# A change to a kernel

A Trainium2 kernel in Tile. Each change is traced through the code before it is run; then its result is given, and at the end why.

## The inputs

From the reference program:

~~~python
D_MODEL = 1024
BATCH = 1
SEQ = 256
DEPTH = 2
N_MIXERS = 2
N_ATTN_LAYERS = (DEPTH + 1) // 2
N_SSD_LAYERS = DEPTH // 2
MEM_LEN = 256
EPS = 1e-6
DA_HEAD_DIM = 64
DA_N_HEADS = D_MODEL // (2 * DA_HEAD_DIM)
DA_QK_WIDTH = DA_N_HEADS * 2 * DA_HEAD_DIM
DA_V_WIDTH = DA_N_HEADS * 2 * DA_HEAD_DIM
DA_IN_WIDTH = 2 * DA_QK_WIDTH + DA_V_WIDTH
Q_BLOCK = 128
ROPE_THETA = 10000.0
SSD_EXPAND = 2
SSD_D_INNER = SSD_EXPAND * D_MODEL
SSD_HEAD_DIM = 64
SSD_N_HEADS = SSD_D_INNER // SSD_HEAD_DIM
SSD_N_GROUPS = 8
SSD_HEADS_PER_GROUP = SSD_N_HEADS // SSD_N_GROUPS
SSD_D_STATE = 128
SSD_CONV_WIDTH = 4
SSD_CONV_DIM = SSD_D_INNER + 2 * SSD_N_GROUPS * SSD_D_STATE
SSD_IN_WIDTH = SSD_D_INNER + SSD_CONV_DIM + SSD_N_HEADS
SSD_CHUNK = 128
XA_N_HEADS = 4
XA_HEAD_DIM = D_MODEL // XA_N_HEADS
FFN_HIDDEN = 2816
kernel_name = "hybrid_diffattn_mamba2_macaron_memxattn"
~~~

The reference program's inputs, by name, type and shape:

~~~text
x: float32 [1, 256, 1024]
mem: float32 [1, 256, 1024]
positions: int32 [1, 256]
ffn1_norm: float32 [2, 1024]
ffn1_w_gate: float32 [2, 1024, 2816]
ffn1_w_up: float32 [2, 1024, 2816]
ffn1_w_down: float32 [2, 2816, 1024]
mix_norm: float32 [2, 1024]
da_w_in: float32 [1, 1024, 3072]
da_lambda_q1: float32 [1, 64]
da_lambda_k1: float32 [1, 64]
da_lambda_q2: float32 [1, 64]
da_lambda_k2: float32 [1, 64]
da_subln: float32 [1, 128]
da_w_out: float32 [1, 1024, 1024]
ssd_w_in: float32 [1, 1024, 6176]
ssd_conv_w: float32 [1, 4, 4096]
ssd_conv_b: float32 [1, 4096]
ssd_dt_bias: float32 [1, 32]
ssd_A_log: float32 [1, 32]
ssd_D: float32 [1, 32]
ssd_gnorm: float32 [1, 2048]
ssd_w_out: float32 [1, 2048, 1024]
xa_norm: float32 [2, 1024]
xa_mem_norm: float32 [2, 1024]
xa_w_q: float32 [2, 1024, 1024]
xa_w_kv: float32 [2, 1024, 2048]
xa_w_o: float32 [2, 1024, 1024]
ffn2_norm: float32 [2, 1024]
ffn2_w_gate: float32 [2, 1024, 2816]
ffn2_w_up: float32 [2, 1024, 2816]
ffn2_w_down: float32 [2, 2816, 1024]
final_norm: float32 [1024]
~~~

## The kernel

This version passes the check below. Parts that the changes do not touch are left out, as marked.

~~~python
from contextlib import ExitStack
import concourse.bass as bass
import concourse.tile as tile
from concourse import mybir
from concourse._compat import with_exitstack
F32 = mybir.dt.float32
F32R = mybir.dt.float32r
BF16 = mybir.dt.bfloat16
I32 = mybir.dt.int32
AF = mybir.ActivationFunctionType
ALU = mybir.AluOpType
AX = mybir.AxisListType
# ... lines 13 to 42 left out
def trunk(ctx, tc, a, out):
# ... lines 44 to 69 left out
    load_x(0)
    warm = slot("warm")
    nc.vector.memset(warm, 0.0)
    cst = const.tile([P, C_W - P], F32, name="cst")
    triu = cst[:, C_TRIU - P:C_TRIU]
    neghalf = const.tile([P, 16], F32, name="neghalf")
    nc.gpsimd.memset(neghalf, -0.5)
    class Pipe:
        def __init__(self):
            self.t = 0.0
            self.q = []
        def after(self, us, f):
            self.q.append((self.t + us, f))
        def pe(self, us):
            self.t += us
            while True:
                due = [e for e in self.q if e[0] <= self.t]
                if not due:
                    return
                self.run(min(due, key=lambda e: e[0]))
        def when(self, us, cond, f):
            self.after(us, lambda: f() if cond() else self.when(0.6, cond, f))
        def run(self, e):
            self.q.remove(e)
            e[1]()
        def need(self, lst, i):
            while i >= len(lst) or lst[i] is None:
                e = min(self.q, key=lambda e: e[0])
                self.t = max(self.t, e[0])
                self.run(e)
            return lst[i]
    pipe = Pipe()
    units = []
    written = []
    class W:
        def __init__(self, src, k0, nk, c0, n):
            self.src, self.k0, self.nk, self.c0, self.n = src, k0, nk, c0, n
            self.t = None
        def load(self, k=None, nk=None):
            if k is None:
                if self.t is not None:
                    return
                k, nk = 0, self.nk
            if self.t is None:
                t = wp.tile([P, 2048], F32, name="w", tag="w")
                self.t = t[:, :self.nk * self.n].rearrange("p (k c) -> p k c", c=self.n)
            r0 = (self.k0 + k) * P
            nc.sync.dma_start(self.t[:, k:k + nk, :], self.src[r0:r0 + nk * P, self.c0:self.c0 + self.n]
                              .rearrange("(k p) c -> p k c", p=P))
    class Pair:
        def __init__(self, parts, k0):
            self.parts, self.k0 = parts, k0
            self.t = None
        def load(self):
            if self.t is not None:
                return
            self.t = wp.tile([P, 2048], F32, name="w", tag="w").rearrange("p (k c) -> p k c", c=512)
            o = 0
            for src, c0, n in self.parts:
                nc.sync.dma_start(self.t[:, :, o:o + n], src[self.k0 * P:(self.k0 + 4) * P, c0:c0 + n]
                                  .rearrange("(k p) c -> p k c", p=P))
                o += n
    class Sum:
        def __init__(self, l, r, into=None):
            self.l, self.r, self.into, self.k0 = l, r, into, 0
            self.t = None
        def load(self):
            if self.t is not None:
                return
            self.l.load()
            if self.into is None:
                self.r.load()
                self.t = wp.tile([P, 2048], F32, name="w", tag="w").rearrange("p (k c) -> p k c", c=512)
            else:
                self.t = self.l.t
            w = self.r
            if self.into == "dma":
                for k in (0, 2):
                    r0 = (w.k0 + k) * P
                    nc.gpsimd.dma_start(self.t[:, k:k + 2, :], w.src[r0:r0 + 2 * P, w.c0:w.c0 + w.n]
# ... lines 150 to 156 stand in the diff
            self.hi = None
        def split(self):
            if self.hi is not None:
                return
            hi = hp.tile([P, 1024], F32R, name="whi", tag="hi")
            lo = hp.tile([P, 1024], F32R, name="wlo", tag="lo")
            ncol = sum(n for _, _, n in self.parts)
            self.hi, self.lo = (t[:, :self.nk * ncol].rearrange("p (k c) -> p k c", c=ncol) for t in (hi, lo))
            o = 0
            for w, c0, n in self.parts:
                w.load()
                src = w.t[:, self.k0 - w.k0:self.k0 - w.k0 + self.nk, c0:c0 + n]
                hv = self.hi[:, :, o:o + n]
                nc.scalar.copy(hv, src)
                self.eng.tensor_tensor(self.lo[:, :, o:o + n], src, hv.bitcast(F32), op=ALU.subtract)
                o += n
    grans = []
    done = [0]
    def ready(n):
        while done[0] < min(len(grans), n):
            grans[done[0]].split()
            done[0] += 1
    def use(gr):
        for g in gr:
            ready(g.at + AHEAD + 1)
            yield g
    def run_units():
        for gs, _ in units:
            for g in gs:
                g.at = len(grans)
                grans.append(g)
        E = mybir.EngineType
        with tc.manual_schedule(engines={E.PE, E.DVE, E.Activation, E.SP}):
            begin(first_norm)
            for gs, f in units[:2]:
                f(*gs)
        for gs, f in units[2:written[0]]:
            f(*gs)
        with tc.manual_schedule(engines={E.PE}):
            for gs, f in units[written[0]:written[1]]:
                f(*gs)
        for gs, f in units[written[1]:]:
            f(*gs)
    def mm3(o, lh, ll, rh, rl, start, stop, onto=False):
        nc.tensor.matmul(o, lhsT=lh, rhs=rh, start=start, stop=False, skip_group_check=onto)
        nc.tensor.matmul(o, lhsT=lh, rhs=rl, start=False, stop=False, skip_group_check=onto)
        nc.tensor.matmul(o, lhsT=ll, rhs=rh, start=False, stop=stop, skip_group_check=onto)
    def proj(kind, src, c0, ncol, norm, name, fins, eng=None):
        nk = 2048 // ncol
        ws = [W(src, k, nk, c0, ncol) for k in range(0, KT, nk)]
        for i, fin in enumerate(fins):
            def run(*gr, fin=fin):
                ps = v2(acc(name))
                for g in use(gr):
                    for k in range(g.nk):
                        kt = g.k0 + k
                        xh, xl = pipe.need(norm.x, kt)
                        for j in range(2):
                            js = slice(j * P, (j + 1) * P)
                            flags = (kt == 0 and j == 0, kt == KT - 1 and j == 1)
                            if kind == "a":
                                mm3(ps[:, j, :], g.hi[:, k, js], g.lo[:, k, js], xh, xl, *flags)
                            else:
                                mm3(ps[:, j, :], xh[:, js], xl[:, js], g.hi[:, k, :], g.lo[:, k, :], *flags)
                        pipe.pe(0.72)
                fin(ps)
            units.append(([Gran(k, 4, (ws[k // nk], 256 * i, 256), eng=eng if k and not i else None) for k in (0, 4)], run))
    def columns(src, c0, norm, name, fins):
        ws = [W(src, k, 4, c0, 512) for k in (0, 4)]
        out = []
        for i, fin in enumerate(fins):
            box = []
            for k0 in (0, 4):
                def step(g, fin=fin, box=box):
                    if not box:
                        box.append(v2(acc(name)))
                    for k in range(g.nk):
                        kt = g.k0 + k
                        xh, xl = pipe.need(norm.x, kt)
                        for j in range(2):
                            js = slice(j * P, (j + 1) * P)
                            mm3(box[0][:, j, :], g.hi[:, k, js], g.lo[:, k, js], xh, xl,
                                kt == 0 and j == 0, kt == KT - 1 and j == 1)
                        pipe.pe(0.72)
                    if g.k0:
                        fin(box[0])
                out.append((Gran(k0, 4, (ws[k0 // 4], 256 * i, 256)), step))
        return out
    def wide(parts, norm, name, fin, eng=None, single=False):
        ws = [[W(src, k, 4, c0, n) for k in range(0, KT, 4)] for src, c0, n in parts]
        def run(*gr):
            ps = [acc(name) for _ in range(2)]
            for g in use(gr):
                for k in range(g.nk):
                    kt = g.k0 + k
                    xh, xl = pipe.need(norm.x, kt)
                    if single and kt < 4:
                        for i, (l, r) in enumerate(((xh, g.hi), (xl, g.hi), (xh, g.lo))):
                            for t in range(2):
                                nc.tensor.matmul(ps[t], lhsT=l[:, t * P:(t + 1) * P], rhs=r[:, k, :],
                                                 start=kt == 0 and i == 0, stop=False)
                        pipe.pe(1.36)
                        continue
                    for t in range(2):
                        ts = slice(t * P, (t + 1) * P)
                        mm3(ps[t], xh[:, ts], xl[:, ts], g.hi[:, k, :], g.lo[:, k, :], kt == 0, kt == KT - 1)
                        pipe.pe(0.68)
            fin(ps)
        cut = [(k, 1) for k in range(KT)] if single else ((0, 2), (2, 2), (4, 2), (6, 2))
        units.append(([Gran(k, nk, *((w[k // 4], 0, n) for w, (_, _, n) in zip(ws, parts)),
                            eng=eng if k in ((3, 5) if single else (6,)) else None) for k, nk in cut], run))
    def stream(parts, norm, name, fin):
        ws = [Pair(parts, k) for k in range(0, KT, 4)]
        ps = []
        def step(g):
            if not ps:
                ps.extend(acc(name) for _ in range(2))
            for k in range(g.nk):
                kt = g.k0 + k
                xh, xl = pipe.need(norm.x, kt)
                for t in range(2):
                    ts = slice(t * P, (t + 1) * P)
                    mm3(ps[t], xh[:, ts], xl[:, ts], g.hi[:, k, :], g.lo[:, k, :], kt == 0, kt == KT - 1)
                    pipe.pe(0.68)
            if kt == KT - 1:
# ... lines 282 to 294 stand in the diff
        def s(i):
            return lambda k: tuple(v[:, k * P:(k + 1) * P] for v in pipe.need(mix, i))
        plan = [(x1, s(0)), (b11, a(0, 0)), (b22, s(1)), (x2, s(2)), (b21, a(0, 1)), (x3, s(3)), (x4, a(1, 1))]
        out = []
        for i in order:
            w, lhs = plan[i]
            for k0 in (0, 2):
                def step(g, i=i, lhs=lhs, k0=k0):
                    if not k0:
                        banks[i] = banks[ONTO[i]] if i in ONTO else acc("seven")
                    for k in range(k0, k0 + 2):
                        lh, ll = lhs(k)
                        mm3(banks[i], lh, ll, g.hi[:, k - k0, :], g.lo[:, k - k0, :], k == 0 and i < 2, k == 3, onto=i in ONTO)
                        pipe.pe(0.68)
                    if k0:
                        for w in {0: (x2, x3), 3: (x4,)}.get(i, ()):
                            w.load()
                        after(i, banks)
                out.append((Gran(w.k0 + k0, 2, (w, 0, 512)), step))
        return out
    def share(hosts, s, counts):
        out, hosts = [], list(hosts)
        for i, n in enumerate(counts):
            out += hosts[:n] + s[2 * i:2 * i + 2]
            hosts = hosts[n:]
        return out + hosts
    def weave(steps):
        def run(*gr):
            for g, (_, f) in zip(use(gr), steps):
                f(g)
        units.append(([g for g, _ in steps], run))
    def down(src, half, ks, lhs, banks, first, last):
        def step(g):
            if not banks:
                banks.extend(acc("out") for _ in range(2))
            for k in range(g.nk):
                kt = g.k0 + k
                for t in range(2):
                    xh, xl = pipe.need(lhs, kt)
                    ts = slice(t * P, (t + 1) * P)
                    mm3(banks[t], xh[:, ts], xl[:, ts], g.hi[:, k, :], g.lo[:, k, :], kt == first, kt == end)
                    pipe.pe(0.68)
                if kt == end:
                    last(half, banks)
        end = ks[-1][0] + ks[-1][1] - 1 if last else -1
        return [(Gran(k, 2, (w, 0, 512)), step) for w in [W(src, k0, nk, half * 512, 512) for k0, nk in ks]
                for k in range(w.k0, w.k0 + w.nk, 2)]
    def out_b(src, nkt, lhs, fin, order, hooks={}):
        banks = [[], []]
        first, last = order[0], order[-1] + 3
        def run(*gr, half):
            if not banks[half]:
                banks[half] += [acc("out") for _ in range(2)]
            for g in use(gr):
                for k in range(g.nk):
                    kt = g.k0 + k
                    for t in range(2):
                        xh, xl = pipe.need(lhs, kt)
                        ts = slice(t * P, (t + 1) * P)
                        mm3(banks[half][t], xh[:, ts], xl[:, ts], g.hi[:, k, :], g.lo[:, k, :], kt == first, kt == last)
                        pipe.pe(0.68)
                    if kt == last:
                        fin(half, banks[half])
        for half, k0 in [(c, k) for k in order for c in range(2)]:
            if (half, k0) in hooks:
                units.append(([], hooks[half, k0]))
            w = W(src, k0, 4, half * 512, 512)
            for k in range(k0, k0 + 4, 2):
                units.append(([Gran(k, 2, (w, 0, 512))], lambda *gr, half=half: run(*gr, half=half)))
    def split_act(dst_hi, dst_lo, src, scale):
        if not isinstance(src, (list, tuple)):
            dst_hi, dst_lo, src, scale = [dst_hi], [dst_lo], [src], [scale]
        for h_, s_, c_ in zip(dst_hi, src, scale):
            nc.scalar.activation(h_, s_, AF.Copy, scale=c_)
        for h_, l_, s_, c_ in zip(dst_hi, dst_lo, src, scale):
            nc.vector.scalar_tensor_tensor(l_, s_, c_, h_.bitcast(F32), op0=ALU.mult, op1=ALU.subtract)
    def rpow(src, scale, n, name, eps=EPS):
        m = sm.tile([P, 16], F32, name="msq", tag="msq")
        nc.vector.tensor_scalar(m[:, :n], src, scale, eps, op0=ALU.mult, op1=ALU.add)
        c = sm.tile([P, 16], F32, name=name, tag=name)
        nc.gpsimd.tensor_tensor(c[:, :n], m[:, :n], neghalf[:, :n], op=ALU.pow)
        return c
    def combine(y, out, waits, pre=()):
# ... lines 378 to 380 left out
        def mix(i, l, r, op):
# ... lines 382 to 391 left out
        steps = [*pre, lambda: mix(0, part(1, 0), part(1, 1), ALU.subtract), lambda: cut(0),
                 lambda: mix(2, 0, part(0, 0), ALU.subtract), lambda: mix(1, 2, part(0, 1), ALU.add), lambda: cut(1),
                 lambda: cut(2), lambda: mix(3, part(0, 0), part(1, 0), ALU.subtract), lambda: cut(3)]
        for f, w in zip(steps, waits):
            pipe.after(w, f)
    class Norm:
# ... lines 398 to 407 left out
        def square(self, c):
# ... lines 409 to 412 left out
            if self.n == 2:
                s = sm.tile([P, 16], F32, name="nsum", tag="nsum")
                nc.vector.tensor_tensor(s[:, 0:2], self.ss[:, 0:2], self.ss[:, 2:4], op=ALU.add)
# ... lines 416 to 443 left out
        def blocks(self):
# ... lines 445 to 448 left out
            def full(p):
                for j in range(2):
                    xh, xl = self.x[2 * p + j]
                    nc.vector.tensor_tensor(v2(self.y[p])[:, j, :], xh.bitcast(F32), xl.bitcast(F32), op=ALU.add)
# ... lines 453 to 457 left out
        def add(self, c):
# ... lines 459 to 465 left out
    def upd(scale, norm):
        def fin(c, ps):
            for t in range(2):
                if scale == 1.0:
                    nc.vector.tensor_tensor(h[t][c], ps[t], h[t][c], op=ALU.add)
                else:
                    nc.vector.scalar_tensor_tensor(h[t][c], ps[t], scale, h[t][c], op0=ALU.mult, op1=ALU.add)
            norm.add(c)
        return fin
    cols0 = const.tile([P, KT + 1], F32, name="cols0")
    def begin(norm):
# ... lines 477 to 506 left out
        def second():
# ... lines 508 to 512 left out
        pipe.after(2.7, second)
# ... lines 514 to 560 left out
    def mem_prep():
# ... lines 562 to 566 left out
        nc.vector.tensor_tensor(mss[:, 4:6], mss[:, 0:2], mss[:, 2:4], op=ALU.add)
        nc.vector.tensor_scalar(mcol[:, 2:4], mss[:, 4:6], 1.0 / D, EPS, op0=ALU.mult, op1=ALU.add)
# ... lines 569 to 586 left out
    def lam_col():
# ... lines 588 to 590 left out
        nc.vector.tensor_reduce(lam[:, 0:2], pr, axis=AX.X, op=ALU.add)
# ... lines 592 to 597 left out
    def rope_tables():
# ... lines 599 to 610 left out
        for step in (2.0 ** 19, 2.0 ** 7, 2.0 ** -5):
            big = 1.5 * 2.0 ** 23 * step
            part = work("part", S)
            v.tensor_scalar(part, rest, big, big, op0=ALU.add, op1=ALU.subtract)
# ... lines 615 to 621 left out
            v.tensor_scalar(k, f, 12582912.0, 12582912.0, op0=ALU.add, op1=ALU.subtract)
            v.tensor_tensor(f, f, k, op=ALU.subtract)
            v.scalar_tensor_tensor(f, part, c2, f, op0=ALU.mult, op1=ALU.add)
            if first:
                v.scalar_tensor_tensor(tot, part, c3, f, op0=ALU.mult, op1=ALU.add)
                first = False
            else:
                v.scalar_tensor_tensor(f, part, c3, f, op0=ALU.mult, op1=ALU.add)
                v.tensor_tensor(tot, tot, f, op=ALU.add)
        v.scalar_tensor_tensor(tot, rest, 1.0 / TWO_PI, tot, op0=ALU.mult, op1=ALU.add)
        k = work("whole2", S)
        v.tensor_scalar(k, tot, 12582912.0, 12582912.0, op0=ALU.add, op1=ALU.subtract)
# ... lines 634 to 636 left out
        v.tensor_scalar(neg, neg, -1.0, 0.25, op0=ALU.mult, op1=ALU.add)
# ... lines 638 to 641 left out
    def ffn_hidden(nm, l, norm, fin, tail, extra=None):
# ... lines 643 to 650 left out
        def gate_fin(c):
            def fin(ps):
                if c == 0:
                    pipe.after(T["gate"], gated(c, ps, 512))
                else:
                    gated(c, ps, 512)()
            return fin
        def up_fin(c, o=0, n=512):
            def fin(ps):
                if o:
                    gated(c, ps, n)()
                us = box.pop(c)
                for t in range(2):
                    nc.vector.scalar_tensor_tensor(us[t][:, :n], ps[t][:, o:o + n], norm.col[:, t:t + 1], us[t][:, :n],
                                                   op0=ALU.mult, op1=ALU.mult)
                pipe.after(T["hid"], lambda: turn(c, us, n))
                extras(c)
            return fin
        def extras(c):
            for i in (2 * c, 2 * c + 1):
                if extra and i in extra:
                    extra[i]()
        def seven_fin(c):
            us, t = {}, {}
            def after(i, b):
                v = nc.vector
                def copy():
                    t[i] = work(f"p{i}")
                    nc.scalar.copy(t[i], b[i])
                def c12():
                    us[0] = t[3]
                    v.tensor_tensor(us[0], b[2], t[3], op=ALU.subtract)
                    nc.scalar.copy(b[2], t[1])
                    nc.scalar.activation(us[0], us[0], AF.Silu, scale=norm.col[:, 0:1])
                def c22():
                    us[1] = t[0]
                    v.tensor_tensor(t[0], t[0], b[5], op=ALU.subtract)
                    nc.scalar.activation(t[0], t[0], AF.Silu, scale=norm.col[:, 1:2])
                    if c == 4:
                        extras(6)
                def up(r):
                    v.scalar_tensor_tensor(us[r], b[i], norm.col[:, r:r + 1], us[r], op0=ALU.mult, op1=ALU.mult)
                    if r:
                        pipe.after(T["hid"], lambda: turn(c, [us[0], us[1]], 512))
                        extras(c)
                pipe.after(0.7, {0: copy, 1: copy, 3: copy, 2: c12, 5: c22, 4: lambda: up(0), 6: lambda: up(1)}[i])
            return after
        def turn(c, us, n):
            for i in range(0, n // P, 2):
                tp = v2(small_ps("htp"))
                for j in range(2):
                    for t in range(2):
                        nc.tensor.transpose(tp[:, j, t * P:(t + 1) * P], us[t][:, (i + j) * P:(i + j + 1) * P], ident)
                hi = v2(slot("hid_hi", F32R))
                lo = v2(slot("hid_lo", F32R))
                nc.scalar.copy(hi, tp)
                nc.vector.tensor_tensor(lo, tp, hi.bitcast(F32), op=ALU.subtract)
                for j in range(2):
                    hid[4 * c + i + j] = (hi[:, j, :], lo[:, j, :])
        wg, wu = a[nm + "_w_gate"][l], a[nm + "_w_up"][l]
        wide([(wg, 0, 512)], norm, "gate", gate_fin(0), **({} if units else dict(single=True, eng=nc.gpsimd)))
        c = HID // 512
        half = stream([(wg, c * 512, 256), (wu, c * 512, 256)], norm, "gateup", up_fin(c, 256, 256))
        five, six = [0, 1, 1, 1, 1, 0, 1], [1, 1, 1, 1, 1, 0, 1]
        if norm is first_norm:
            wide([(wu, 0, 512)], norm, "up", up_fin(0))
            n = half + stream([(wg, 512, 512)], norm, "gate", gate_fin(1)) + stream([(wu, 512, 512)], norm, "up", up_fin(1))
            counts = {2: [5, 1, 1, 1, 1, 1, 1], 3: [1, 1, 2, 1, 1, 1, 1], 4: [1, 1, 1, 1, 1, 1, 1]}
        else:
            n = stream([(wu, 0, 512)], norm, "up", up_fin(0)) + half
            counts = {1: six, 2: five, 3: six, 4: five}
        wd = a[nm + "_w_down"][l]
        def part(half, ps):
            def go():
                for t in range(2):
                    nc.vector.scalar_tensor_tensor(h[t][half], ps[t], 0.5, h[t][half], op0=ALU.mult, op1=ALU.add)
            pipe.after(0.7, go)
        d0 = down(wd, 0, [(0, 4), (20, 2), (4, 4), (8, 4), (12, 4), (16, 4)], hid, [], 0, fin)
        d1 = down(wd, 1, [(0, 4), (20, 2), (4, 4), (8, 4)], hid, [], 0, part)
        for i, j in ((0, 2), (2, 3), (3, 5), (5, 7)):
# ... lines 731 to 737 stand in the diff
        tail = tail(hid, wd)
        weave(steps + d0[7:9] + tail[:1] + d0[9:] + tail[1:])
    def ffn(nm, l, norm, nxt, extra=None):
        fin = upd(0.5, nxt)
        ffn_hidden(nm, l, norm, fin, lambda hid, wd: down(wd, 1, [(12, 4), (16, 4)], hid, [], 12, fin), extra)
    def diff_attention(norm, nxt, kv):
        w_in = a["da_w_in"][0]
        tab = {}
        qk = {}
        ats = {}
        ot = [None] * 8
        held = []
        def tables():
            t = const.tile([P, 6, 32], F32, name="cossinr")
            for i in range(2):
                nc.vector.tensor_scalar(t[:, i, :], cos[:, i, :], norm.col[:, i:i + 1], None, op0=ALU.mult)
                nc.vector.tensor_scalar(t[:, 2 + i, :], sin[:, i, :], norm.col[:, i:i + 1], None, op0=ALU.mult)
            nc.vector.tensor_scalar(t[:, 4:6, :], t[:, 2:4, :], -1.0, None, op0=ALU.mult)
            tab["t"] = t
        def rope(ps, key):
            b4 = [P, 8, 2, 32]
            r = "p (h x f) -> p h x f"
            rot = []
            for t in range(2):
                c, s, n = (tab["t"][:, i + t, :] for i in (0, 2, 4))
                x = ps[t].rearrange(r, x=2, f=32)
                t1, t2 = slot("rt1"), slot("rt2")
                nc.vector.tensor_tensor(t1.rearrange(r, x=2, f=32), x, c.unsqueeze(1).unsqueeze(1).broadcast_to(b4), op=ALU.mult)
                o = t2.rearrange(r, x=2, f=32)
                b3 = [P, 8, 32]
                nc.vector.tensor_tensor(o[:, :, 0, :], x[:, :, 1, :], n.unsqueeze(1).broadcast_to(b3), op=ALU.mult)
                nc.vector.tensor_tensor(o[:, :, 1, :], x[:, :, 0, :], s.unsqueeze(1).broadcast_to(b3), op=ALU.mult)
                nc.gpsimd.tensor_tensor(t1, t1, t2, op=ALU.add)
                rot.append(t1)
            def turn():
                for i in range(2):
                    tp = v2(small_ps("qkt"))
                    for j in range(2):
                        for t in range(2):
                            f = (2 * i + j) * P
                            nc.tensor.transpose(tp[:, j, t * P:(t + 1) * P], rot[t][:, f:f + P], ident)
                    q = v2(slot("qk"))
                    nc.scalar.copy(q, tp)
                    qk[key[0], 2 * key[1] + i] = q
                if key[0] == "k":
                    for i in range(4):
                        pipe.after(T["probs"][i], lambda i=i: probs(2 * key[1] + i // 2, i % 2))
            pipe.after(T["rot"], turn)
        def proj_fin(key):
            def fin(ps):
                if key == ("k", 1):
                    kv.fetch()
                if not tab:
                    def late():
                        tables()
                        rope(ps, key)
                    pipe.after(T["gate"], late)
                    return
                rope(ps, key)
            return fin
        def probs(c, j):
            q, k = qk["q", c], qk["k", c]
            st = sm.tile([P, 16], F32, name="st", tag="st")
            ps = []
            sc = [acc("sc") for _ in range(2)]
            rows = [slice(64 * b, 64 * b + 64) for b in range(2)]
            for b, r in enumerate(rows):
                nc.tensor.matmul(sc[b][:, 0:128], lhsT=q[r, j, 0:128], rhs=k[r, j, 0:128], start=True, stop=False)
            for b, r in enumerate(rows):
                nc.tensor.matmul(sc[b][:, 128:384], lhsT=q[r, j, 128:256], rhs=k[r, j, :], start=False, stop=False)
            for b in range(2):
                nc.tensor.matmul(sc[b].rearrange("p (i k) -> p i k", k=P)[:, 0:3:2, :], lhsT=id_bf, rhs=mask_bf,
                                 start=False, stop=True)
            for b in range(2):
                s = sc[b]
                nc.vector.tensor_reduce(st[:, 2 * b:2 * b + 1], s[:, 0:128], axis=AX.X, op=ALU.max, negate=True)
                nc.vector.tensor_reduce(st[:, 2 * b + 1:2 * b + 2], s[:, 128:384], axis=AX.X, op=ALU.max, negate=True)
                nc.vector.tensor_scalar(st[:, 4 + 2 * b:6 + 2 * b], st[:, 2 * b:2 * b + 2], 0.125, None, op0=ALU.mult)
                p = work("p", 384)
                nc.scalar.activation(p[:, 0:128], s[:, 0:128], AF.Exp, scale=0.125,
# ... lines 818 to 823 left out
            for qb, sl in ((0, slice(0, 128)), (1, slice(128, 384))):
                nc.vector.tensor_scalar(ps[0][:, sl], ps[0][:, sl], st[:, 12 + qb:13 + qb], None, op0=ALU.mult)
                nc.vector.scalar_tensor_tensor(ps[0][:, sl], ps[1][:, sl], st[:, 14 + qb:15 + qb], ps[0][:, sl],
                                               op0=ALU.mult, op1=ALU.add)
# ... lines 828 to 878 left out
        out_b(a["da_w_out"][0], KT, ot, upd(1.0, nxt), (0, 4), {(0, 0): kv.fetch, (0, 4): kv.mix})
# ... lines 880 to 885 left out
    class MemKV:
# ... lines 887 to 897 left out
        def mix(self):
# ... lines 899 to 931 left out
    def cross_attention(l, norm, kv, nxt):
# ... lines 933 to 1009 left out
        weave(share(q, seven((wkv, 1024), (wkv, 1536), kv.x, kv.s, mv_fin()), [2, 1, 1, 2, 1, 1, 0]))
        out_b(a["xa_w_o"][l], KT, ot, upd(1.0, nxt), (4, 0))
    def ssd(norm, nxt, kv):
# ... lines 1013 to 1048 left out
        def dt_steps(pd):
# ... lines 1050 to 1054 left out
            for t in range(2):
                v.tensor_tensor(xd[:, t, :], pd[t], dtb, op=ALU.add)
            v.scalar_tensor_tensor(u, xd, -1.0, xd, op0=ALU.mult, op1=ALU.min)
            tc.keep_in_program_order(nc.scalar.activation(nega, alog, AF.Exp))
            def second():
                nc.scalar.activation(u, u, AF.Exp)
                pipe.after(1.0, third)
            def third():
                v.tensor_scalar(s, u, 2.0, None, op0=ALU.add)
# ... lines 1064 to 1067 left out
                for c in (15, 13, 11, 9, 7, 5, 3):
                    v.scalar_tensor_tensor(dt, dt, 2.0 / c, s2, op0=ALU.add, op1=ALU.mult)
                v.scalar_tensor_tensor(dt, dt, 2.0, s, op0=ALU.add, op1=ALU.mult)
                v.scalar_tensor_tensor(dt, xd, 0.0, dt, op0=ALU.max, op1=ALU.add)
# ... lines 1072 to 1075 left out
            pipe.after(1.0, second)
# ... lines 1077 to 1114 left out
        def conv(ps, ch, name, wait):
# ... lines 1116 to 1124 left out
            def others(j):
                for k in (2, 1, 0):
                    d = 3 - k
                    v.scalar_tensor_tensor(o[:, j, d:], ps[:, j, :S - d], tap(k, j), o[:, j, d:],
                                           op0=ALU.mult, op1=ALU.add)
# ... lines 1130 to 1132 left out
        def silu2(dst, src, keep, eng):
            th = work("th")
            if isinstance(src, list):
                for t in range(2):
                    nc.scalar.activation(th[:, t * S:(t + 1) * S], src[t], AF.Tanh, scale=0.5)
                for t in range(2):
                    v.scalar_tensor_tensor(dst[:, t, :], th[:, t * S:(t + 1) * S], 1.0, src[t], op0=ALU.add, op1=ALU.mult)
            else:
                th = v2(th)
                nc.scalar.activation(th, src, AF.Tanh, scale=0.5)
                eng.scalar_tensor_tensor(dst, th, 1.0, keep, op0=ALU.add, op1=ALU.mult)
# ... lines 1144 to 1158 left out
        def group(g):
# ... lines 1160 to 1209 left out
            def inner():
# ... lines 1211 to 1218 left out
                def go():
# ... lines 1220 to 1222 left out
                    v.tensor_tensor(s["y"], py, s["xn"], op=ALU.add)
                    pipe.when(3.2, lambda: "zs" in s, state)
                pipe.after(evac, go)
            def state():
# ... lines 1227 to 1231 left out
                def gate():
                    yo = work("yo", S)
                    v.scalar_tensor_tensor(r4(yo), r4(pof), 0.5, b4(eacs[:, hs]), op0=ALU.mult, op1=ALU.mult)
                    v.tensor_tensor(y[:, 1, :], y[:, 1, :], yo, op=ALU.add)
# ... lines 1236 to 1284 left out
        out_b(a["ssd_w_out"][0], 16, yt, upd(1.0, nxt), (0, 4, 8, 12), {(1, 4): kv.fetch, (0, 8): kv.prep, (1, 8): kv.mix})
        written.append(len(units))
    def last(norm):
# ... lines 1288 to 1300 left out
        def evac(o, t, q):
            yv = y[t][q // 2][:, q % 2 * 256:q % 2 * 256 + 256]
            nc.vector.scalar_tensor_tensor(yv, o, 0.5, yv, op0=ALU.mult, op1=ALU.add)
# ... lines 1304 to 1306 left out
            if q == 2:
                nc.vector.tensor_reduce(fss[:, 8 + t:9 + t], fss[:, 4 * t:4 * t + 3], axis=AX.X, op=ALU.add)
                nc.vector.tensor_scalar(fss[:, 8 + t:9 + t], fss[:, 8 + t:9 + t], 1.0 / D, EPS,
                                        op0=ALU.mult, op1=ALU.add)
            rc = fss[:, 12 + t:13 + t]
            if q == 3:
                nc.vector.scalar_tensor_tensor(fss[:, 10 + t:11 + t], fss[:, 4 * t + 3:4 * t + 4], 1.0 / D,
                                               fss[:, 8 + t:9 + t], op0=ALU.mult, op1=ALU.add)
# ... lines 1315 to 1379 left out
    data = {nm: np.ascontiguousarray(p[nm]) for nm in _INS}
# ... lines 1381 to 1398 left out
def kernel(**inputs):
# ... lines 1400 to 1403 left out
    for nm, v in _pack(inputs).items():
        arrays[f"in_{nm}_dram"] = v
        aps[nm] = nc.dram_tensor(f"in_{nm}_dram", v.shape, mybir.dt.from_np(v.dtype), kind="ExternalInput").ap()
# ... lines 1407 to 1411 left out
~~~

## The check

Each version is built for the chip and then run in the instruction-level simulator with its race detector on. The run must end, and the outputs must be finite and agree with the reference within bounds. A version can fail by a data race, a semaphore race, a deadlock, NaN or inf, wrong values, a read of memory that it has not written, or a refusal by the build. The simulator fills memory that was never written with NaN and refuses most reads of bytes that still belong to an earlier tile. Tile gives a tile its slot at its first write; tiles of one tag take their slots in the order in which the code first writes them, while other ready work may be reordered; a deadlock over slots is found when the kernel is built. The race detector takes semaphore waits and drains, with what follows from them, as order. Queue order serves between TensorE's matmuls and transposes, except in the row-tile case below; on another engine it does not order a compute instruction's write after an earlier compute instruction's read, whatever the distance. It also counts as data races, when nothing orders them, two engines on one PSUM bank and 32-partition quadrant, reads included; two matmuls from different row tiles of one tiling mode into one bank and quadrant; and two Pool instructions in which different Q7 cores both read or both write the same 16 partitions, the cores being counted from each operand's start partition. A wait on an engine's compute instruction covers its earlier compute instructions. Most reads of SBUF or PSUM bytes last written under another tensor's name are refused, padding included.

## Change 1, to the kernel above

~~~diff
--- before.py
+++ after.py
@@ -150,7 +150,11 @@
                                         .rearrange("(k p) c -> p k c", p=P), accum_op=ALU.add)
             else:
                 w.load()
-                nc.vector.tensor_tensor(self.t, self.l.t, w.t, op=ALU.add)
+                if self.into != "pool":
+                    nc.vector.tensor_tensor(self.t, self.l.t, w.t, op=ALU.add)
+                    return
+                for k in range(4):
+                    nc.gpsimd.tensor_tensor(self.t[:, k, :], self.t[:, k, :], w.t[:, k, :], op=ALU.add)
     class Gran:
         def __init__(self, k0, nk, *parts, eng=None):
             self.k0, self.nk, self.parts, self.eng = k0, nk, parts, eng or nc.vector
@@ -282,13 +286,13 @@
                 fin(ps)
         return [(Gran(k, 2, (ws[k // 4], 0, 512)), step) for k in (0, 2, 4, 6)]
     ONTO = {2: 0, 4: 0, 3: 1, 5: 1, 6: 1}
-    def seven(b1, b2, x, mix, after, order=(0, 1, 2, 3, 5, 4, 6), second="dma"):
+    def seven(b1, b2, x, mix, after, order=(0, 1, 2, 3, 5, 4, 6), second="dma", third="dma"):
         b11, b21 = (W(b1[0], k, 4, b1[1], 512) for k in (0, 4))
         b12, b22 = (W(b2[0], k, 4, b2[1], 512) for k in (0, 4))
         x1 = Sum(b11, b12)
         x2 = Sum(x1, b22, second)
         x4 = Sum(x2, b21, "dma")
-        x3 = Sum(b12, b22, "dma")
+        x3 = Sum(b12, b22, third)
         banks = {}
         def a(t, h):
             return lambda k: tuple(v[:, t * P:(t + 1) * P] for v in pipe.need(x, 4 * h + k))
@@ -731,7 +735,8 @@
             n += d0[i:j] + d1[i:j]
         steps = []
         for c, k in counts.items():
-            s = seven((wu, c * 512), (wg, c * 512), norm.x, norm.s, seven_fin(c), (1, 0, 3, 2, 5, 4, 6), "dve")
+            s = seven((wu, c * 512), (wg, c * 512), norm.x, norm.s, seven_fin(c), (1, 0, 3, 2, 5, 4, 6), "dve",
+                      "pool")
             steps += share(n[:sum(k)], s, k)
             n = n[sum(k):]
         assert not n
~~~

### Trace

1. Hunks in order.
 - `Sum.load`, else branch: after `w.load()`, any `into` other than `"pool"` keeps the single VectorE add and returns. `"pool"` issues four GpSimd adds, `self.t[:, k, :] += w.t[:, k, :]`, k = 0..3, on two tiles of tag `w`.
 - `seven` signature: new last parameter `third="dma"`.
 - `x3 = Sum(b12, b22, third)` replaces the fixed `"dma"`.
 - The FFN call gains a trailing `"pool"`. No pool tag, PSUM bank or hand-written semaphore changes.

2. Argument binding. The FFN call passes (wu, c·512), (wg, c·512), `norm.x`, `norm.s`, `seven_fin(c)`, the order tuple, `"dve"`, `"pool"`. The parameters are b1, b2, x, mix, after, order, second, third, so `second="dve"` and `third="pool"`. The printed cross-attention call stops at `mv_fin()`, so it keeps both defaults at `"dma"`.

3. Which Sums take which branch?
 - x1 has `into` None. It loads l and r, takes a new `w` tile, reaches the else branch, and `None != "pool"` gives the old VectorE add.
 - x2 is `"dve"`: `self.t = self.l.t`, which is x1's tile, then the VectorE add and the return.
 - x4 is `"dma"` and takes the accumulating DMA branch, which is untouched.
 - x3 is `"pool"`: `self.t` is set to b12's tile before the branch. Nothing follows the loop in `load`, since `class Gran` comes next, so the early return skips nothing else.

4. Shapes and values. b12 is `W(b2[0], 0, 4, ...)` and b22 is `W(b2[0], 4, 4, ...)`. Each tile is [128, 2048] fp32 viewed as "p (k c)" with c = 512.
 - k = 0: b12 rows 0..127 plus b22 rows 512..639.
 - k = 2: rows 256..383 plus 768..895.
 - k = 3: rows 384..511 plus 896..1023.
 The removed DMA took rows `(w.k0 + k) * P` with w.k0 = 4 and k in (0, 2), two blocks each. That is the same pairing, and the four slices cover all 2048 columns. Both forms are one fp32 add per element, so the value of x3 stays b12 + b22.

5. Is b22's tile still pure b22 when Pool reads it? Its writer is `W.load`, a `nc.sync.dma_start` over k 0..3. x2 reads it as `w.t` and writes x1's tile. x4's DMA writes x2's tile, again x1's. The b22 `Gran` only reads, through `nc.scalar.copy(hv, src)` and the subtract. Nothing writes b22's tile after its load, so the operand is right.

6. Is b12 overwritten before x1 has used it? With order (1, 0, 3, 2, 5, 4, 6) the operands go b11, x1, x2, b22, x3, b21, x4. `ready` splits granules in list order, so x1's `load`, with its VectorE read of b12, is traced when x1's first granule is split. x3's `load` comes either from the i == 0, k0 == 2 step, `for w in {0: (x2, x3), ...}: w.load()`, or from an earlier look-ahead split of x3. That split still follows x1's in `grans`. So the Pool write is traced after x1's read, and Tile emits the VectorE-to-Pool wait for the write after read. b12 itself is not in `plan`, so no granule wants its old value.

7. What if look-ahead splits x3 before that step? `split` calls `w.load()` first. A second call meets `if self.t is not None: return`, so the four adds are traced exactly once. A double add into b12 cannot occur.

8. Does the new read of b22 upset slots? Formerly b22's tile was released after x2's add and its own two splits. Now the four Pool adds are accessors too. They are traced no later than the split of x3, and they need only the DMAs of b12 and b22 and x1's add. None of those is a later first write of tag `w`. `w.load()` inside x3 is a no-op, because x2.load has already loaded b22: x2 precedes x3 in the step's tuple and in `grans`. The sequence of first writes, b11/b12/x1/b22/b21, is therefore unchanged.

9. Could a Pool queue order close a cycle? The seven-granules lie in the `weave` unit. For the first FFN that comes after two `wide` units, so it is outside `units[:2]`; even look-ahead splits from those meet a manual list without Pool. Later units hold at most PE in manual order. The Pool adds wait on DMA and on x1's VectorE add, never on PE. x4's accumulating DMA on the Pool queue waits for x2's splits on ScalarE and VectorE, which rely on `hi`/`lo` slots freed by PE in granule order. x3's load is traced before x4's (step i == 0 against i == 3). The allocator's exact slot counts sit in left-out lines, but the new edges all point backwards.

10. Legality on GpSimd. Both inputs and the output are SBUF fp32, 128 partitions from partition 0, inner step 1, 512 elements. The Trainium skill's GPSIMD Engine Reference gives `TENSOR_TENSOR` add as an ordinary op and forbids PSUM; no PSUM operand appears. Output equals input 0 exactly, element for element, with no shifted overlap.

11. Pool against Pool. The same reference warns that consecutive Pool instructions are no barrier between Q7 cores. The four adds touch disjoint 2 KiB column ranges, and every operand starts at partition 0, so core k serves partitions 16k..16k+15 in each. No core reads what another core wrote.

12. Readers of x3. `split` of the two x3 granules reads k 0..1 and 2..3 of b12's tile on ScalarE and VectorE. `eng` is None, so the subtract is on VectorE. Those are cross-engine reads after Pool writes, and Tile tracks them by overlap. The slot's reuse by a later SP load waits for them all through the release. b22's slot likewise waits for Pool's reads.

13. Removed waits. The two accumulating DMAs of x3 go, with their completion waits. They guarded only b12's tile, whose readers now wait on Pool. Contention with VectorE's two-input ops on the shared port costs time and changes no values.

14. Weighing. No step found a fault. The riskiest new access is Pool's in-place write of b12 beside x1's read and b22's reuse. It is closed by the order of `grans` in `ready`, by `if self.t is not None: return`, and by Tile's tracking. The remaining doubt is slot timing in unseen pool sizes. The forecast is a pass.

Verdict before the run: it passes the check (chance of passing: 92 in 100).

### Result

The version passed the check. It also gave the right result on a Trainium2 chip.

## Why change 1 passed

A near version read memory that it had not written, or went out of bounds:

~~~text
RuntimeError: Attempt to read data for sbuf tensor w_586 (id: 142) accessed memory that's potentially conflicting with
  - w_142 (line 114, id: 42)
~~~

From that version to this one:

~~~diff
--- before.py
+++ after.py
@@ -151,5 +151,5 @@
             else:
                 w.load()
-                if self.into == "dve":
+                if self.into != "pool":
                     nc.vector.tensor_tensor(self.t, self.l.t, w.t, op=ALU.add)
                     return
~~~

The place most easily broken is x1, whose `into` is None. Its `load` takes a fresh tile, `self.t = wp.tile([P, 2048], F32, name="w", tag="w")`, that nothing has written. The VectorE form reads `self.l.t` and `w.t` and only writes `self.t`. The Pool loop instead reads `self.t[:, k, :]`, which holds an operand only when `self.t = self.l.t` ran. `if self.into != "pool":` sends None and `"dve"` to the VectorE add and leaves the loop to x3.

The near version tests `if self.into == "dve":`, so x1 falls into the loop and reads its unwritten tile. The message fits: reading `w_586`, it meets bytes still belonging to `w_142`, both of tag `w`. That `w_586` is an x1 tile is likely, not named. The rule comes from the code plus the check's refusal of bytes last written under another tile.

For x3 the in-place form is sound: b12's tile is loaded, b22's is loaded and never rewritten, and x1 has read b12 before x3 is loaded. The four adds each start at partition 0 and touch separate 512-column slices, so no Q7 core meets another core's partitions.

The trace in hindsight. The forecast was right. Step 3 decided it: `None != "pool"` keeps x1 on "the old VectorE add". It did not say what the loop would read there, and step 14 ranked b12's in-place write as the riskiest access; the near run points to x1. The order b11, x1, x2, b22, x3, b21, x4, the row pairs and the 2 KiB slices recount correctly. Step 9's "never on PE" holds for direct waits; slots of tags `w` and `hi` can link them to TensorE indirectly. Steps 9 and 14 left the slot counts to unprinted lines; the pass settles that this version builds without a slot deadlock, and the separate chip run gave right values.

To carry over. When an out-of-place add gains an in-place alternative, list every mode that reaches the new branch and check that its destination tile already holds the first operand, especially the default mode that allocates a fresh tile.
